# A change to a kernel

A Trainium2 kernel in Tile. Each change is traced through the code before it is run; then its result is given, and at the end why.

## The inputs

From the reference program:

~~~python
D_MODEL = 1024
BATCH = 1
SEQ = 512
DEPTH = 2
GRID_W = 64
CTX_LEN = 256
HEAD_DIM = 64
SCALE = HEAD_DIM ** -0.5
ROPE_HALF = HEAD_DIM // 2
ROPE_FREQS = HEAD_DIM // 4
ROPE_THETA = 10000.0
Q_BLOCK = 128
A_HEADS = 8
A_KV_HEADS = 2
B_HEADS = 8
B_KV_HEADS = 2
WINDOW = 128
C_HEADS = 8
NA_ROWS = 8
NA_COLS = 16
D_HEADS = 8
DECAY_LORA = 64
ICLR_LORA = 64
GATE_LORA = 128
GN_EPS = 64e-5
RMS_EPS = 1e-6
NEG_INF = -1e30
FFN_HIDDEN = -(-8 * D_MODEL // (3 * 256)) * 256
A_Q = A_HEADS * HEAD_DIM
A_KV = A_KV_HEADS * HEAD_DIM
B_Q = B_HEADS * HEAD_DIM
B_KV = B_KV_HEADS * HEAD_DIM
C_W = C_HEADS * HEAD_DIM
D_W = D_HEADS * HEAD_DIM
EVEN_WIDTHS = (A_Q, A_KV, A_KV, B_Q, B_KV, B_KV)
EVEN_IN = A_Q + 2 * A_KV + B_Q + 2 * B_KV
EVEN_MIX = A_Q + B_Q
D_SHIFT_W = 3 * D_W + DECAY_LORA + ICLR_LORA + GATE_LORA
ODD_IN = 3 * C_W + D_SHIFT_W
ODD_MIX = C_W + D_W
N_EVEN = (DEPTH + 1) // 2
N_ODD = DEPTH // 2
_first_inputs = first_inputs
_narrow_inputs = first_inputs
N_MOD = 6
def setup_inputs(seed=0):
    out = dict(first_inputs(seed))
    for name, value in second_inputs(seed + 1).items():
        if name != "x":
            out[name + "_2"] = value
    return out
def setup_inputs(seed=0):
    import zlib
    import numpy as np
    out = dict(_drawn_inputs(seed))
    spreads = {}
    factors = {'rpb_c': 3.354, 'ln_x_b': 2.758, 'norm_g_2': 3.632, 'ssd_conv_b_2': 7.589, 'ssd_d_2': 8.0}
    for name, (base, spread) in spreads.items():
        noise = np.random.default_rng([zlib.crc32(name.encode()), seed]).standard_normal(out[name].shape)
        drawn = base * np.exp(spread * noise) if base else spread * noise
        out[name] = jnp.asarray(drawn.astype(out[name].dtype))
    for name, factor in factors.items():
        out[name] = (out[name] * factor).astype(out[name].dtype)
    return out
~~~

## The kernel

This version passes the check below. Parts that the changes do not touch are left out, as marked.

~~~python
from contextlib import ExitStack
import numpy as np
import concourse.bacc as bacc
import concourse.bass as bass
import concourse.tile as tile
from concourse import bass_utils, mybir
F32 = mybir.dt.float32
F32R = mybir.dt.float32r
AF = mybir.ActivationFunctionType
ALU = mybir.AluOpType
AX = mybir.AxisListType
PSUM = bass.MemoryType.PSUM
P = 128
D = 1024
# ... lines 15 to 35 left out
def _consts():
# ... lines 37 to 66 left out
    return [{k: c[k] for k in ks.split()} for ks in
# ... lines 68 to 116 left out
def pack(i):
# ... lines 118 to 167 left out
    k_, v_, lr_, q_, r_, u_, g_ = np.split(w, [256, 768, 800, 1056, 1568, 2080], axis=1)
# ... lines 169 to 186 left out
    vs["cb"] = _cols(a["ssd_conv_b_2"][0])
# ... lines 188 to 202 left out
    after = iter(())
# ... lines 204 to 220 left out
    run(base)
class Prog:
    def pool(self, es, name, bufs, side="left", **k):
        return es.enter_context(self.tc.tile_pool(name=name, bufs=bufs, side=side, reuse_waits="tile", **k))
    def __init__(self, tc, aps, off, es):
        self.tc, self.nc, self.a = tc, tc.nc, aps
        nc = self.nc
        self.big = self.pool(es, "big", 1)
        self.off, self.at = off, {}
        for n in ("vecs", "consts"):
# ... lines 231 to 237 stand in the diff
        t0, n = seg
        return self.x[TX][:, k, t0 - TX:t0 - TX + n] if t0 >= TX else self.x[0][:, k, t0:t0 + n]
    def load_c(self, name, pool):
        t = pool.tile(list(self.a[name].shape), F32, name=name)
        self.nc.sync.dma_start(out=t, in_=self.a[name])
        for k, (o, n) in self.off[name].items():
            self.at[k] = t[:, o:o + n]
    def v(self, name):
        return self.at[name]
    c = v
    def bank(self, n=512, rows=P):
        return self.ps.tile([P, 512], F32, tag="mm", name="mm")[:rows, :n]
    def bank2(self):
        return self.ps2.tile([P, 1024], F32, tag="s2", name="s2")
    def psum(self, es, **bufs):
        self.ps = self.pool(es, "ps", bufs["mm"], space=PSUM)
        if "s2" in bufs:
            self.ps2 = self.pool(es, "ps2", bufs["s2"], space=PSUM)
        if "tp" in bufs:
            self.pst = self.pool(es, "pst", bufs["tp"], space=PSUM)
    def weights(self, side):
        self.wes = ExitStack()
        self.wp = self.pool(self.wes, "wp", 2, side)
    def sbuf(self, es, side="left"):
# ... lines 262 to 277 stand in the diff
        whi, wlo = w
        for k in range(kt):
            s, e = k == 0, k == kt - 1
            for o, (ah, al) in zip(outs, acts):
                nc.tensor.matmul(o, whi(k), ah(k), start=s, stop=False)
            for o, (ah, al) in zip(outs, acts):
                nc.tensor.matmul(o, whi(k), al(k), start=False, stop=False)
            for o, (ah, al) in zip(outs, acts):
                nc.tensor.matmul(o, wlo(k), ah(k), start=False, stop=e)
    def dense(self, dr, kt, act, segs):
        hi, lo = self.load_w(dr, kt)
# ... lines 289 to 349 left out
    def mod_dots(self, blk, l, out, pool):
# ... lines 351 to 354 left out
        cb = pool.tile([P, 2, D], F32, name="cb")
        nc.sync.dma_start(out=cb, in_=self.a[f"cv_{blk}"].rearrange("i d -> (i d)").partition_broadcast(P))
# ... lines 357 to 361 left out
        def step(n):
            if n == 0:
                load(0)
                self.tc.keep_in_program_order(nc.scalar.activation(out=cb, in_=cb, func=AF.Silu))
            for j in (2 * n, 2 * n + 1):
                load(j + 1)
                w = loaded.pop(j)
                for i in range(2):
                    t = pool.tile([P, D], F32, tag="wdot", name="wdot")
                    dot = nc.vector.scalar_tensor_tensor(out=t, in0=w, scalar=1.0, in1=cb[:, i], op0=ALU.mult, op1=ALU.mult,
# ... lines 372 to 374 left out
            nc.vector.tensor_tensor(out=o, in0=o, in1=bm[:, 2 * n:2 * n + 2].unsqueeze(2).to_broadcast([P, 2, 2]), op=ALU.add)
        return [lambda n=n: step(n) for n in range(24)]
    def mod_chunks(self, st, out):
# ... lines 378 to 380 left out
        def step(n, bufs=None):
# ... lines 382 to 389 left out
            nc.scalar.copy(e, ps[:, 0:256])
            pt = self.bank_t()
            for j in range(2):
                nc.tensor.transpose(pt[:, 128 * j:128 * j + 128], e[:, 128 * j:128 * j + 128], self.c("ident"))
            o = out[:, 2 * n:2 * n + 2, :]
            nc.vector.tensor_reduce(out=o, in_=pt[:, 0:256].rearrange("p (j g r) -> p j r g", j=2, g=4)[:, :, 0:2, :],
                                    op=ALU.add, axis=AX.X)
            nc.vector.tensor_tensor(out=o, in0=o, in1=bm[:, 2 * n:2 * n + 2].unsqueeze(2).to_broadcast([P, 2, 2]),
                                    op=ALU.add)
        return [lambda *b, n=n: step(n, *b) for n in range(24)]
    def fill(self, n):
        for _ in range(min(n, len(self.fill_q))):
            self.fill_q.pop(0)()
    def gain(self, name, mod, i0, out=None, at=slice(0, KD)):
        g = out if out is not None else self.big.tile([P, KD, 2], F32, tag="gains", name=f"gs_{name}", bufs=2)
        self.nc.vector.scalar_tensor_tensor(out=g[:, at], in0=mod[:, i0:i0 + 8][:, at], scalar=1.0,
                                            in1=self.v(name)[:, at].unsqueeze(2).to_broadcast([P, at.stop - at.start, 2]),
# ... lines 407 to 437 left out
    def rsqrt(self, ps, n):
        nc = self.nc
        r = self.wk.tile([P, TX], F32, tag="rs", name="rs")[:, :n]
        nc.scalar.activation(out=r, in_=ps, func=AF.Ln, bias=self.c("eps"))
        nc.scalar.activation(out=r, in_=r, func=AF.Exp, scale=-0.5)
        return r
    def norm_steps(self, hi, lo, segs, gs, mod, i_sh, cm=False, rstd=None, by_seg=True):
# ... lines 445 to 454 left out
    def norm_tile(self, hi, lo, k, seg, r, base, gs, mod, i_sh, cm):
# ... lines 456 to 467 left out
        nc.scalar.activation(out=h, in_=t, func=AF.Identity, bias=sh)
        nc.vector.scalar_tensor_tensor(out=pv(lo[:, k, at]), in0=t, scalar=sh, in1=h.bitcast(F32), op0=ALU.add, op1=ALU.subtract)
    def final(self, name, out=None):
        nc = self.nc
        with ExitStack() as es:
            self.psum(es, mm=2)
# ... lines 474 to 489 left out
    def squares(self, m, segs, pss):
# ... lines 491 to 496 left out
        for acc, g, pss in todo:
            for seg, ps in zip(segs, pss):
                at = acc[:, seg[0]:seg[0] + seg[1]]
                nc.scalar.activation(out=ps if m else at, in_=self.xs(m, seg), func=AF.Square, scale=g)
# ... lines 501 to 506 left out
    def folded(self, gs):
# ... lines 508 to 514 left out
        def rstd(seg):
# ... lines 516 to 524 left out
            nc.scalar.activation(out=la, in_=ps[0], func=AF.Ln, bias=self.c("eps"))
            nc.scalar.activation(out=w, in_=la, func=AF.Exp, scale=-1.0)
            nc.vector.tensor_tensor(out=w, in0=w, in1=ps[1], op=ALU.mult)
            nc.scalar.activation(out=w, in_=w, func=AF.Ln, bias=self.c("eps"))
            nc.vector.tensor_tensor(out=w, in0=w, in1=la, op=ALU.add)
            nc.scalar.activation(out=w, in_=w, func=AF.Exp, scale=-0.5)
            nc.scalar.activation(out=r, in_=la, func=AF.Exp, scale=-0.5)
# ... lines 532 to 539 left out
    def ffn(self, blk, l, mod, gs, segs, first, last, ahead=None):
# ... lines 541 to 544 left out
        with ExitStack() as es:
            self.psum(es, mm=8)
# ... lines 547 to 555 left out
            if ahead:
                self.fill_q = self.mod_dots(*ahead, hp)
            j0 = 0
            for nj in (8, 7, 7):
                ah = hp.tile([P, 8, nt], F32R, tag="ah", name="ah")
                al = hp.tile([P, 8, nt], F32R, tag="al", name="al")
                for j in range(nj):
# ... lines 563 to 567 left out
                    for (t0, n), g_, u_ in zip(loc if j0 + j else first, pg, pu):
# ... lines 569 to 571 left out
                        self.split(ah[:, j, t0:t0 + n], al[:, j, t0:t0 + n], g)
# ... lines 573 to 582 left out
            assert not self.fill_q
# ... lines 584 to 597 left out
    def evac(self, out, pss, segs):
        for ps, (t0, n) in zip(pss, segs):
            self.nc.scalar.copy(out[:, t0:t0 + n], ps)
# ... lines 601 to 610 left out
    def stack_q(self, src, pool, n=T):
        nc = self.nc
        res = []
        for h in range(2):
            a, b = 64 * h, 64 - 64 * h
            st = pool.tile([P, n], F32R, tag=f"qst{h}", name="qst")
            nc.scalar.copy(st[a:a + 64, :n], src[a:a + 64, :n])
            nc.vector.tensor_tensor(out=st[b:b + 64, :n], in0=src[a:a + 64, :n], in1=st[a:a + 64, :n].bitcast(F32),
                                    op=ALU.subtract)
            res.append(st)
        return res
    def stack_k(self, src, h, pool, n=T, tag="kst"):
        nc = self.nc
        a, b = 64 * h, 64 - 64 * h
        hi = pool.tile([P, T], F32R, tag=f"{tag}h{h}", name="ksth")
        lo = pool.tile([P, T], F32R, tag=f"{tag}l{h}", name="kstl")
        s = src[a:a + 64, :n]
        nc.scalar.copy(hi[a:a + 64, :n], s)
        nc.scalar.copy(hi[b:b + 64, :n], s)
        for o in (a, b):
            nc.vector.tensor_tensor(out=lo[o:o + 64, :n], in0=s, in1=hi[a:a + 64, :n].bitcast(F32), op=ALU.subtract)
# ... lines 632 to 634 left out
        hi, lo = kst
# ... lines 636 to 641 left out
    def softmax(self, S, n, pool, scale, sink=None):
        nc = self.nc
        st = pool.tile([P, 4], F32, tag="st", name="st", bufs=8)
        m, nm, l, e = (st[:, i:i + 1] for i in range(4))
        nc.vector.tensor_reduce(out=m, in_=S, op=ALU.max, axis=AX.X)
        if sink is None:
            nc.vector.tensor_scalar(out=nm, in0=m, scalar1=-scale, scalar2=None, op0=ALU.mult)
        else:
            nc.vector.tensor_scalar(out=nm, in0=m, scalar1=-scale, scalar2=sink[1], op0=ALU.mult, op1=ALU.min)
            nc.scalar.activation(out=e, in_=sink[0], func=AF.Exp, bias=nm)
        p = pool.tile([P, T], F32, tag="p", name="p", bufs=3)[:, :n]
        nc.scalar.activation(out=p, in_=S, func=AF.Exp, bias=nm, scale=scale, accum_out=l)
# ... lines 654 to 658 left out
    def attend(self, units, keys, first, third, pool, background, n=12):
# ... lines 660 to 662 left out
        for i in range(nu + 3):
# ... lines 664 to 670 left out
            if 0 <= v < nu:
                u, p = pend.pop(0)
                pt, halves = self.transpose_p(p, keys(u) * P, pool, v)
# ... lines 674 to 681 left out
            if 0 <= v < nu:
                pts.append(pt)
# ... lines 684 to 687 left out
    def transpose_p(self, p, n, pool, eng):
        kt = n // P
        pt = pool.tile([P, 6, P], F32, tag="pt", name="pt", bufs=3)[:, :kt]
        return pt, self.transpose_steps(p, kt, pt, eng)
    def transpose_steps(self, p, kt, pt, eng):
        nc = self.nc
        for i, k0 in enumerate(range(0, kt, 3)):
# ... lines 695 to 698 left out
            src = ps[:, :w * P].rearrange("p (k q) -> p k q", q=P)
            if (eng + i) % 2 == 0:
                nc.scalar.copy(pt[:, k0:k0 + w], src)
            else:
                nc.vector.tensor_copy(pt[:, k0:k0 + w], src)
# ... lines 704 to 709 left out
    def even(self, mod, gs, begin):
        nc, a = self.nc, self.a
        segs = (SEG_X, SEG_C)
        with ExitStack() as es:
            pool = lambda name, bufs: self.pool(es, name, bufs)
            e2 = ExitStack()
            self.psum(e2, mm=2, s2=2, tp=1)
            psy = self.pool(e2, "psy", 1, space=PSUM)
# ... lines 718 to 750 left out
            def done_v(hf, pv):
                v = ep.tile([P, T], F32, tag="qn", name="v")
                yield from self.evac(v, pv, segs)
                for i in range(2):
                    pt = self.bank_t()
                    for j in range(3):
                        nc.tensor.transpose(pt[:, j * P:j * P + P], v[:, (3 * i + j) * P:(3 * i + j + 1) * P], self.c("ident"))
                    nc.vector.tensor_copy(vt[:, 3 * i:3 * i + 3, 128 * hf:128 * hf + 128], pt[:, 0:384].rearrange("p (k q) -> p k q", q=P))
# ... lines 759 to 792 left out
            def third(u, pts):
# ... lines 794 to 801 left out
                if b == nb - 1:
                    nc.scalar.copy(y[:, 4 * att + qt, half * TX:half * TX + nb * P], yp[:, :nb * P])
# ... lines 804 to 827 left out
            self.fill(len(self.fill_q))
            yh = ep.tile([P, KD, T], F32R, tag="ehi", name="yh")
            yl = ep.tile([P, KD, T], F32R, tag="elo", name="yl")
            for k in range(KD):
                for t0, n in segs:
                    self.split(yh[:, k, t0:t0 + n], yl[:, k, t0:t0 + n], y[:, k, t0:t0 + n])
            e2.close()
            self.psum(es, mm=8)
# ... lines 836 to 838 left out
    def odd(self, mod, gs):
        nc, a = self.nc, self.a
        with ExitStack() as outer:
            dp = self.pool(outer, "oddd", 1, space=bass.MemoryType.DRAM)
            R = dict(y=self.x[TX].rearrange("p k t -> p (k t)").rearrange("p (g t) -> p g t", g=4))
            with ExitStack() as es:
# ... lines 845 to 848 left out
                with ExitStack() as e2:
                    self.psum(e2, mm=2, s2=2, tp=1)
                    psy = self.pool(e2, "psy", 1, space=PSUM)
# ... lines 852 to 864 left out
                for nm, shape in (("bo", [P, 4, TX]), ("gt", [P, 4, TX]), ("r", [P, 4, TX]), ("v", [P, 4, TX]), ("k", [P, 4, T]), ("kap", [P, 4, T]), ("vtok", [T, 512])):
                    R[nm] = dp.tile(shape, F32, name=f"{nm}_d")
                with ExitStack() as e2:
                    self.psum(e2, mm=6, tp=2)
                    self.rwkv_inputs(R, hi, lo)
                    self.fill(len(self.fill_q))
            self.wes.close()
            self.wp = self.pool(outer, "wp", 3, "right")
            self.rwkv(R, mod, outer, inner)
    def neighbourhood(self, yc, hi, lo, psy):
        nc, a = self.nc, self.a
        win = a["wo_in"]
        with ExitStack() as es:
# ... lines 878 to 894 left out
            def done_v(p, po):
# ... lines 896 to 905 left out
                bias = []
# ... lines 907 to 921 left out
            def first(u):
                p, m, h = u
                kst, qst, vt, bias = ready[p]
# ... lines 925 to 953 left out
    def rwkv_inputs(self, R, hi, lo):
        nc, a = self.nc, self.a
        both = (SEG_X, SEG_C)
        with ExitStack() as es:
# ... lines 958 to 1068 left out
            def values(p):
                def done(po):
# ... lines 1071 to 1075 left out
                    for i in range(2):
                        pt = self.bank_t()
# ... lines 1078 to 1086 left out
    def rwkv(self, R, mod, outer, inner):
# ... lines 1088 to 1090 left out
        with ExitStack() as es:
# ... lines 1092 to 1125 left out
            def turn(ps, src):
                for j in range(2):
                    nc.tensor.transpose(ps[:, P * j:P * j + P], src[:, 2 * j:2 * j + 2].rearrange("p g t -> p (g t)"), ident)
# ... lines 1129 to 1133 left out
            def pre(d, i):
# ... lines 1135 to 1146 left out
                if (d, g) not in ths:
                    b0 = base(2 * g)
                    th = up.tile([P, 2, 4, P], F32, tag="th", name="th")
                    for q, rhs in ((0, R["ru"]), (1, R["ra"])):
# ... lines 1151 to 1154 left out
                        nc.scalar.activation(out=th[:, q], in_=ps.rearrange("p (q t) -> p q t", q=4), func=AF.Tanh, scale=0.5)
# ... lines 1156 to 1164 left out
                nc.vector.tensor_tensor(out=ld, in0=L, in1=ld, op=ALU.subtract)
                E = up.tile([P, 4, 2, 64], F32, tag="E", name="E", bufs=3)
                e0, e1 = E[:, :, 0], E[:, :, 1]
                nc.scalar.activation(out=e0, in_=ld, func=AF.Exp)
                nc.scalar.activation(out=em, in_=L, func=AF.Exp, scale=-1.0)
                gc = up.tile([P, 4], F32, tag="gc", name="gc", bufs=4)
                nc.scalar.activation(out=gc, in_=L[:, :, 63 if d == 0 else 0], func=AF.Exp)
# ... lines 1172 to 1174 left out
                nc.vector.scalar_tensor_tensor(out=kd, in0=av, scalar=-1.0,
                                               in1=self.v("k_a").unsqueeze(2).to_broadcast([P, 4, 64]),
# ... lines 1177 to 1185 left out
                if isx:
                    nc.scalar.activation(out=e1, in_=L, func=AF.Exp)
# ... lines 1188 to 1194 left out
                nc.scalar.copy(A, stack(ps))
# ... lines 1196 to 1199 left out
                nc.vector.tensor_tensor(out=X, in0=i64, in1=X, op=ALU.subtract)
                expand(bx, X, (nc.scalar, nc.scalar))
                yield
                def inverse_t():
# ... lines 1204 to 1206 left out
                    nc.scalar.copy(Ti, stack(ps))
# ... lines 1208 to 1215 left out
                if isx:
                    u.update(rk=bd("rk"), rb=bd("rb"))
# ... lines 1218 to 1222 left out
                    for h in range(2):
                        nc.vector.tensor_tensor(out=on(u["rb"], h), in0=ps[HALF[h]], in1=mask(d, 7)[HALF[h]], op=ALU.mult)
                yield
                if i < 11:
# ... lines 1227 to 1229 left out
                    nc.scalar.copy(u["kt"], stack(ps))
# ... lines 1231 to 1234 left out
                    nc.scalar.copy(u["bt"], ps)
                yield
                for l in range(1, 6):
# ... lines 1238 to 1249 left out
                    nc.vector.tensor_tensor(out=blk(X), in0=blk(X), in1=blk(stack(pd)), op=ALU.subtract)
                    if l < 5:
                        for h in range(2):
                            nc.scalar.copy(blk(on(bx, h)), blk(X[HALF[h]]))
# ... lines 1254 to 1271 left out
            def serial(d, i):
# ... lines 1273 to 1279 left out
                nc.scalar.activation(out=on(r1, 0), in_=stack(p1)[HALF[0]], func=AF.Copy, scale=-1.0)
# ... lines 1281 to 1285 left out
                nc.scalar.copy(un, stack(p2))
                yield
                if i < 11:
# ... lines 1289 to 1296 left out
                    gcb = u["gc"].unsqueeze(2).to_broadcast([P, 4, 64])
# ... lines 1298 to 1305 left out
                if isx:
                    py = pb()
                    prod(py, (N, u["b1"]), (u["vs"], u["rk"]), (un, u["rb"]))
                    c = ci - 4
                    yy = y[:, :, 64 * c:64 * c + 64]
                    if (c < 4) == (d == 0):
                        nc.scalar.copy(yy, stack(py))
# ... lines 1313 to 1319 left out
            def others():
                yh, yl = parts()
                for k in range(4):
                    t = self.wp.tile([P, 4, P], F32, tag="w", name="yck").rearrange("p k t -> p (k t)")
                    nc.sync.dma_start(out=t, in_=R["yc"][:, k])
                    self.split(yh[:, k], yl[:, k], t)
                    yield
                yield from self.odd_out(0, yh, yl, mod)
            def readout(cols, yh, yl):
                of = lambda t_: t_.rearrange("p (n t) -> p n t", t=P)[:, cols]
                for g in range(4):
                    bo, gt, rs, sq = (sm(nm).rearrange("p (n q) t -> p n (q t)", n=2) for nm in ("kx", "kk", "L", "em"))
# ... lines 1332 to 1340 left out
                    nc.scalar.activation(out=rs, in_=pv, func=AF.Ln, bias=self.c("gneps"))
                    nc.scalar.activation(out=rs, in_=rs, func=AF.Exp, scale=-0.5)
# ... lines 1343 to 1345 left out
                    self.split(of(yh[:, g]), of(yl[:, g]), rs)
# ... lines 1347 to 1367 left out
        with ExitStack() as es:
            self.psum(es, mm=8)
# ... lines 1370 to 1379 left out
    def two_halves(self, name, m, k0):
        w = self.load_w(self.a[name][m:m + 2][:, :, k0:k0 + 4].rearrange("m p k n -> p m k n"), KD, split=2)
# ... lines 1382 to 1399 left out
    def ab(self, mod, gs):
        nc, a = self.nc, self.a
        segs = (SEG_X, SEG_C)
        with ExitStack() as es:
            gp = self.pool(es, "abg", 1)
            t = lambda shape, nm, dt=F32: gp.tile([P] + shape, dt, name=nm)
# ... lines 1406 to 1408 left out
            with ExitStack() as e2:
                self.psum(e2, mm=6, tp=2)
                hp = self.pool(e2, "abh", 1, "right")
# ... lines 1412 to 1434 left out
                def plain(j, dst, scale=1.0):
                    def done(po):
                        for o, (t0, n) in zip(po, segs):
                            nc.scalar.activation(out=dst[:, t0:t0 + n], in_=o, func=AF.Copy, scale=scale)
                        yield
                    return dense(j, done)
                with ExitStack() as e3:
# ... lines 1442 to 1449 left out
                    def values(h):
                        def done(po):
                            v = mp.tile([P, T], F32, tag="gu", name="gv", bufs=2)
                            for o, (t0, n) in zip(po, segs):
                                nc.scalar.copy(v[:, t0:t0 + n], o)
                            for _ in range(3):
                                yield
                            for i in range(2):
                                pt = self.bank_t()
                                for j in range(3):
                                    nc.tensor.transpose(pt[:, j * P:j * P + P], v[:, (3 * i + j) * P:(3 * i + j + 1) * P],
                                                        self.c("ident"))
                                nc.vector.tensor_copy(G["vt"][:, 3 * i:3 * i + 3, h], pt[:, 0:384].rearrange("p (k q) -> p k q", q=P))
                                yield
                        return dense(12 + h, done)
                    def norm_v():
                        st = mp.tile([P, 6, 6], F32, name="bst")
                        mv = mp.tile([P, 6, 2], F32, name="bmv")
                        for i in range(6):
                            pt = self.bank_t()
                            for j in range(4):
                                nc.tensor.transpose(pt[:, j * P:j * P + P], gf[:, j, i * P:i * P + P], self.c("ident"))
                            nc.vector.bn_stats(out=st[:, i], in_=pt)
                            nc.vector.bn_aggr(out=mv[:, i], in_=st[:, i])
                            nc.scalar.copy(vn[:, i], pt)
# ... lines 1475 to 1477 left out
                        nc.scalar.activation(out=rs, in_=rs, func=AF.Ln, bias=self.c("eps"))
                        nc.scalar.activation(out=rs, in_=rs, func=AF.Exp, scale=-0.5)
                        for i in range(6):
                            nc.vector.tensor_scalar(out=vn[:, i], in0=vn[:, i], scalar1=mv[:, i, 0:1], scalar2=mv[:, i, 1:2],
                                                    op0=ALU.subtract, op1=ALU.mult)
                            nc.gpsimd.tensor_tensor(out=vn[:, i], in0=vn[:, i], in1=vng, op=ALU.mult)
                            yield
                    def gated(g):
                        def done(po):
# ... lines 1487 to 1489 left out
                            for t0, n in segs:
# ... lines 1491 to 1496 left out
                                nc.vector.tensor_tensor(out=by(s), in0=by(ps),
                                                        in1=spb[:, g].unsqueeze(1).to_broadcast([P, n // P, P]), op=ALU.add)
                                nc.vector.tensor_tensor(out=s, in0=s, in1=u[:, t0:t0 + n], op=ALU.mult)
                                self.split(yh[:, g, t0:t0 + n], yl[:, g, t0:t0 + n], s)
# ... lines 1501 to 1514 left out
            with ExitStack() as e2:
                self.psum(e2, mm=3, tp=3)
                gla["rest"](e2)
                weave(self.out_half("wa_out", 4, (yh, yl), segs, mod), gla["work"](), 0.8)
            self.psum(es, mm=6, tp=2)
# ... lines 1520 to 1522 left out
            for k in range(4):
                for t0, n in segs:
                    self.split(zh[:, k, t0:t0 + n], zl[:, k, t0:t0 + n], G["r"][:, k, t0:t0 + n])
            run(self.out_half("wa_out", 0, (zh, zl), segs, mod, True, 0, KD - 2))
            self.last_pair(self.two_halves("wa_out", KD - 2, 0), 4, (zh, zl), segs, mod, 16)
    def gla_tools(self, G, U, es):
# ... lines 1529 to 1535 left out
        ch = lambda t_: t_.rearrange("p (c t) -> p c t", t=64)
        pools = {0: self.pool(es, "glu0", 1)}
        def prep(p):
            if p == 0:
                self.lnexp()
            for d in range(2):
                gb = self.v("gateb")[:, 2 * d + p:2 * d + p + 1]
                t_ = lambda nm: up.tile([P, T], F32, tag=nm, name=nm)
                e, m, b = t_("e"), t_("m"), t_("b")
                for t0, n in segs:
# ... lines 1546 to 1548 left out
                    nc.scalar.activation(out=e[:, at], in_=ps, func=AF.Abs, bias=gb)
                    nc.vector.tensor_scalar(out=m[:, at], in0=ps, scalar1=gb, scalar2=0.0, op0=ALU.add, op1=ALU.min)
                yield
                nc.scalar.activation(out=e, in_=e, func=AF.Exp, scale=-1.0)
                nc.scalar.activation(out=e, in_=e, func=AF.Ln, bias=1.0)
                nc.vector.tensor_tensor(out=m, in0=m, in1=e, op=ALU.subtract)
                rv = (lambda t_: t_) if d == 0 else (lambda t_: t_[:, ::-1])
                nc.vector.tensor_tensor_scan(out=rv(b), data0=self.c("scan"), data1=rv(m), initial=0.0, op0=ALU.mult, op1=ALU.add)
                last = ch(b)[:, :, 63 if d == 0 else 0]
                yield
                u = {nm: pools[p].tile([P] + shape, F32, name=f"{nm}{d}{p}")
                     for nm, shape in (("qd", [T]), ("kn", [T]), ("kt", [6, P]), ("gl", [12]))}
                nc.scalar.activation(out=u["gl"], in_=last, func=AF.Exp, scale=1.0 / 16)
                nc.vector.tensor_tensor(out=ch(m), in0=last.unsqueeze(2).to_broadcast([P, 12, 64]), in1=ch(b), op=ALU.subtract)
                nc.scalar.activation(out=m, in_=m, func=AF.Exp, scale=1.0 / 16)
                nc.scalar.activation(out=u["kn"], in_=b, func=AF.Exp, scale=-1.0 / 16)
# ... lines 1565 to 1567 left out
                nc.scalar.activation(out=u["qd"], in_=b, func=AF.Exp, scale=1.0 / 16)
                nc.vector.tensor_tensor(out=u["qd"], in0=u["qd"], in1=G["q"][:, p], op=ALU.mult)
                yield
                for i in range(2):
                    pt = self.bank_t()
                    for j in range(3):
                        nc.tensor.transpose(pt[:, j * P:j * P + P], m[:, (3 * i + j) * P:(3 * i + j + 1) * P], ident)
                    nc.scalar.copy(u["kt"][:, 3 * i:3 * i + 3], pt[:, 0:384].rearrange("p (k q) -> p k q", q=P))
                    yield
                U[d, p] = u
        def rest(e2):
            pools[1] = self.pool(e2, "glu1", 1)
            pools["s"] = self.pool(e2, "gls", 1)
            pools["t"] = self.pool(e2, "glt", 2)
            pools["ps"] = self.pool(e2, "gps", 2, space=PSUM)
# ... lines 1583 to 1606 left out
        def group(i0, p):
            tp = pools["t"]
            chunks = [(i, e) for i in range(2) for e in range(2)]
            parts = []
            for h in range(2):
# ... lines 1612 to 1619 left out
                s2 = tp.tile([P, 2, 2, 64], F32, tag=f"s2{h}", name="s2")
                nc.vector.tensor_tensor(out=s2, in0=ps, op=ALU.mult,
                                        in1=self.c("tri").rearrange("p (d l) -> p d l", d=2).unsqueeze(2).to_broadcast([P, 2, 2, 64]))
# ... lines 1623 to 1646 left out
            sq = tp.tile([P, 2, 2, P], F32, tag="osq", name="osq")
            st = tp.tile([P, 4], F32, tag="ost", name="ost")
# ... lines 1649 to 1651 left out
            nc.scalar.activation(out=st, in_=st, func=AF.Ln, scale=1.0 / P, bias=self.c("eps"))
            nc.scalar.activation(out=st, in_=st, func=AF.Exp, scale=-0.5)
            for h, po in enumerate(pos):
                nc.vector.tensor_tensor(out=sq[:, h], in0=po, in1=st[:, 2 * h:2 * h + 2].unsqueeze(2).to_broadcast([P, 2, P]),
# ... lines 1656 to 1659 left out
            pt = self.bank_t()
            for h in range(2):
                for i in range(2):
                    nc.tensor.transpose(pt[:, (2 * h + i) * P:(2 * h + i + 1) * P], sq[:, h, i], ident)
            for h in range(2):
                hd = 2 * p + h
                y = G["r"][:, hd, i0 * P:i0 * P + 256]
                nc.vector.scalar_tensor_tensor(out=y, in0=pt[:, 256 * h:256 * h + 256], scalar=self.v("glag")[:, hd:hd + 1], in1=y,
# ... lines 1668 to 1690 left out
    def ssd_dt(self, n, ps, tmp, pool, Z):
# ... lines 1692 to 1694 left out
        nc.scalar.copy(raw, ps)
        yield
        pt = self.bank_t()
        for c in range(nk):
            nc.tensor.transpose(pt[:, c * P:c * P + P], raw[:, c * P:c * P + P], self.c("ident"))
        t_ = lambda nm: pool.tile([P, nk, 64], F32, name=nm)
        row = lambda nm: self.v(nm).unsqueeze(1).to_broadcast([P, nk, 64])
# ... lines 1702 to 1704 left out
        nc.vector.tensor_tensor(out=z, in0=pt[:, :n].rearrange("p (c j) -> p c j", c=nk)[:, :, 0:64], in1=row("dtb"), op=ALU.add)
        nc.scalar.activation(out=e, in_=z, func=AF.Abs)
        nc.scalar.activation(out=e, in_=e, func=AF.Exp, scale=-1.0)
        ea = pool.tile([P, 64], F32, name="eal")
        nc.scalar.activation(out=ea, in_=self.v("alog"), func=AF.Exp)
# ... lines 1710 to 1720 left out
        nc.vector.scalar_tensor_tensor(out=dta, in0=dt, scalar=-1.0, in1=ea.unsqueeze(1).to_broadcast([P, nk, 64]),
                                       op0=ALU.mult, op1=ALU.mult)
        yield
        yield
        Z.update(dt=dt, ac=t_("ac"), dtw=t_("dtw"), ed=t_("ed"))
        for nm, m0, m1 in (("dtw", "su", "sl"), ("ed", "ones", "ones"), ("ac", "tu", "tl")):
            ps = self.bank_t()
            for c in range(nk):
                for d, m in ((0, m0), (1, m1)):
                    o = 64 * c + 32 * d
                    nc.tensor.matmul(ps[:, o:o + 32], self.c(m), dta[:, c, 32 * d:32 * d + 32], start=True, stop=True)
            src = ps[:, :64 * nk].rearrange("p (c j) -> p c j", c=nk)
            if nm == "ac":
                nc.scalar.copy(Z[nm], src)
            else:
                nc.scalar.activation(out=Z[nm], in_=src, func=AF.Exp, scale=float(D) if nm == "ed" else 1.0)
            yield
        nc.vector.tensor_tensor(out=Z["dtw"], in0=Z["dtw"], in1=dt, op=ALU.mult)
        pt = self.bank_t()
# ... lines 1740 to 1746 stand in the diff
        nc = self.nc
        w = lambda t: self.v("cw")[:, 24 * t + j:24 * t + j + 1]
        pc = bufs[self.nconv % 2]
        self.nconv += 1
        nc.scalar.copy(pc[:, 2:n + 2], ps)
        acc = pool.tile([P, n], F32, tag="cva", name="cva", bufs=2)
        nc.scalar.activation(out=acc, in_=ps, func=AF.Identity, scale=w(2), bias=self.v("cb")[:, j:j + 1])
        for t in (0, 1, 3, 4):
            nc.vector.scalar_tensor_tensor(out=acc, in0=pc[:, t:t + n], scalar=w(t), in1=acc, op0=ALU.mult, op1=ALU.add)
        th = pc[:, 2:n + 2]
        nc.scalar.activation(out=th, in_=acc, func=AF.Tanh)
        nc.vector.scalar_tensor_tensor(out=dst, in0=th, scalar=1.0, in1=acc, op0=ALU.add, op1=ALU.mult)
    def ssd_part(self, n, hi, lo, sp, R):
# ... lines 1760 to 1768 left out
        hb = lambda nm, c, d, g: R[nm][:, c, 32 * d + 8 * g:32 * d + 8 * g + 8].unsqueeze(2).to_broadcast([P, 8, 64])
        tl = lambda nm, shape, bufs: sp.tile([P] + shape, F32, tag=nm, name=nm, bufs=bufs)
        def dense(j, done):
            return self.dense_steps(a["ws_in"][j], KD, (hi, lo), ((0, n),), lambda po: done(po[0]))
        def tokens(src, dst):
            pt = self.bank_t()
            for c in range(nk):
                nc.tensor.transpose(pt[:, c * P:c * P + P], src[:, c * P:c * P + P], self.c("ident"))
            nc.scalar.copy(dst, pt[:, :n].rearrange("p (c j) -> p c j", c=nk))
        def prep(g, r):
            def feature(nm, j):
                def done(ps):
                    r[nm] = tl(nm, [n], 1 if nm == "B" else 2)
                    self.ssd_conv(j, ps, n, sp, cbuf, r[nm])
                    yield
                    if nm == "B":
# ... lines 1785 to 1789 left out
            def inner(i):
                def done(ps):
# ... lines 1792 to 1800 left out
                    if full:
                        nc.scalar.activation(out=x, in_=x, func=AF.Copy, scale=self.v("dskip")[:, 4 * g + i:4 * g + i + 1])
# ... lines 1803 to 1812 left out
        def state(r, c, old, dst, psum, xw):
            ps = psum()
            nc.tensor.matmul(ps, r["Bt"][:, c], xw, start=True, stop=True)
            if old is None:
                nc.scalar.copy(dst, ps)
# ... lines 1818 to 1820 left out
    def ssd(self, mod, gs):
        nc, a = self.nc, self.a
        zbuf = self.x[TX].rearrange("p k t -> p (k t)").rearrange("p (i t) -> p i t", i=4)
        with ExitStack() as es:
            dp = self.pool(es, "ssdd", 1, space=bass.MemoryType.DRAM)
            states = dp.tile([2, 4, P, 512], F32, name="sst")
            acd = dp.tile([4, 64, P], F32, name="acd")
            hp = self.pool(es, "ssdh", 1)
            self.load_c("c_ssd", hp)
            self.load_c("v_ssd", hp)
            for nm in ("cw", "cb"):
                nc.vector.tensor_scalar(out=self.v(nm), in0=self.v(nm), scalar1=0.5, scalar2=None, op0=ALU.mult)
            hi = hp.tile([P, KD, TX], F32R, name="shi")
# ... lines 1834 to 1840 stand in the diff
                run(self.norm_steps(chi, clo, (SEG_C,), gs, mod, 0))
# ... lines 1842 to 1847 stand in the diff
        R = {}
        psg = self.pool(es, "psseg", 2, space=PSUM)
        dense, prep, weigh, decay, state, tl = self.ssd_part(TC, hi, lo, sp, R)
        tmp = sp.tile([P, 4, TC], F32, name="dtmp")
        dts = dense(24, lambda ps: self.ssd_dt(TC, ps, tmp, sp, R))
        rs = [{} for _ in range(4)]
        run(chain([dts] + prep(0, rs[0])))
        psum = lambda: psg.tile([P, 512], F32, tag="seg", name="seg")
        for g in range(4):
            def work():
                for d in range(2):
# ... lines 1859 to 1861 left out
                    state(rs[g], d, None, S, psum, xw[0])
# ... lines 1863 to 1865 left out
                    state(rs[g], 1 - d, old, S2, psum, xw[1])
# ... lines 1867 to 1871 left out
    def ssd_tokens(self, hi, lo, states, acd, zbuf, mod, es):
# ... lines 1873 to 1875 left out
        self.psum(es, mm=2, tp=2)
        psg = self.pool(es, "psseg", 2, space=PSUM)
        psy = self.pool(es, "psy", 2, space=PSUM)
        psum = lambda: psg.tile([P, 512], F32, tag="seg", name="seg")
        R = dict(acd=acd)
# ... lines 1881 to 1885 left out
        def zs(g):
            def one(i):
                def done(ps):
                    z = zbuf[:, i]
                    nc.scalar.activation(out=z, in_=ps, func=AF.Tanh, scale=0.5)
# ... lines 1891 to 1908 left out
        def tail(g, r, t0, n):
# ... lines 1910 to 1924 left out
            nc.scalar.activation(out=q, in_=ps, func=AF.Ln, scale=float(D // 512), bias=self.c("eps"))
            nc.scalar.activation(out=q, in_=q, func=AF.Exp, scale=-0.5)
# ... lines 1927 to 1929 left out
            for i in range(4):
# ... lines 1931 to 1933 left out
                nc.scalar.copy(h, y[:, i])
                nc.vector.tensor_tensor(out=r["yl"][:, i, tt], in0=y[:, i], in1=h.bitcast(F32), op=ALU.subtract)
            yield
        def math(g, r, before, first):
# ... lines 1938 to 1941 left out
            ps = psum()
# ... lines 1943 to 1945 left out
            cb = []
            for d, m in ((0, "tu"), (1, "tl")):
                t_ = tl(f"cb{d}", [nk, P], 1)
                nc.vector.tensor_tensor(out=t_, in0=ps.rearrange("p (c t) -> p c t", c=nk),
                                        in1=self.c(m).unsqueeze(1).to_broadcast([P, nk, P]), op=ALU.mult)
                cb.append(t_)
            units = [(c if d == 0 else nk - 1 - c, d) for c in range(nk) for d in range(2)]
            loaded, made = {}, {}
            def load(u):
                c, d = u
                rb = tl("rb", [8, P], 3)
                j0 = 32 * d + 8 * g
                nc.sync.dma_start(out=rb, in_=acd[c, j0:j0 + 8].rearrange("j t -> (j t)").partition_broadcast(P))
                loaded[u] = rb
            def elementwise(u):
# ... lines 1961 to 1972 stand in the diff
                x = tl("xdt", [512], 2)
                hb = R["dt"][:, c, 32 * d + 8 * g:32 * d + 8 * g + 8].unsqueeze(2).to_broadcast([P, 8, 64])
                nc.gpsimd.tensor_tensor(out=v8(x), in0=v8(r["xt"][:, c]), in1=hb, op=ALU.mult)
                made[u] = rb, ch, x
            yield
            yield from before
            load(units[0])
            load(units[1])
            elementwise(units[0])
            yield
            yield
            for i, u in enumerate(units):
# ... lines 1985 to 1994 left out
                M, ch, x = made.pop(u)
                y = psy.tile([P, 4, P], F32, tag="y", name="y")
                for q in range(4):
                    for w, rhs in ((x, M), (S[d], ch)):
# ... lines 1999 to 2004 left out
                if more:
                    S2 = tl(f"S{d}", [512], 2)
                    state(r, c, old, S2, psum, xw)
# ... lines 2008 to 2016 left out
        before = iter(())
# ... lines 2018 to 2024 left out
def program(tc, aps, off, parts=("L0", "L1", "M0", "M1")):
    nc = tc.nc
    with ExitStack() as es:
# ... lines 2028 to 2035 left out
        def gains(blk, l):
            if (blk, l) not in mods:
                with ExitStack() as e2:
                    K.sbuf(e2)
                    K.fill_q = K.mod_dots(*ahead(blk, l), K.pool(e2, "dots", 1))
# ... lines 2041 to 2043 left out
        if "L0" in parts:
            mod = K.big.tile([P, 48, 2], F32, tag="mod", name="mod_1_0", bufs=2)
            g1 = K.big.tile([P, KD, 2], F32, tag="gains", name="gs_first", bufs=2)
            def begin(pool):
                K.fill_q = K.mod_chunks(K.mod_start(pool), mod)
                first = [K.fill_q[j + 4 * i] for j in range(4) for i in range(2)]
                del K.fill_q[:8]
# ... lines 2051 to 2097 left out
~~~

## The check

Each version is built for the chip and then run in the instruction-level simulator with its race detector on. The run must end, and the outputs must be finite and agree with the reference within bounds. A version can fail by a data race, a semaphore race, a deadlock, NaN or inf, wrong values, a read of memory that it has not written, or a refusal by the build. The simulator fills memory that was never written with NaN and refuses most reads of bytes that still belong to an earlier tile. Tile gives a tile its slot at its first write; tiles of one tag take their slots in the order in which the code first writes them, while other ready work may be reordered; a deadlock over slots is found when the kernel is built. The race detector takes semaphore waits and drains, with what follows from them, as order. Queue order serves between TensorE's matmuls and transposes, except in the row-tile case below; on another engine it does not order a compute instruction's write after an earlier compute instruction's read, whatever the distance. It also counts as data races, when nothing orders them, two engines on one PSUM bank and 32-partition quadrant, reads included; two matmuls from different row tiles of one tiling mode into one bank and quadrant; and two Pool instructions in which different Q7 cores both read or both write the same 16 partitions, the cores being counted from each operand's start partition. A wait on an engine's compute instruction covers its earlier compute instructions. Most reads of SBUF or PSUM bytes last written under another tensor's name are refused, padding included.

## Change 1, to the kernel above

~~~diff
--- before.py
+++ after.py
@@ -231,7 +231,7 @@
             self.load_c(n, self.big)
         xx = self.big.tile([P, KD * T], F32, name="x")
         self.x = {0: xx[:, :KD * TX].rearrange("p (k t) -> p k t", k=KD), TX: xx[:, KD * TX:].rearrange("p (k t) -> p k t", k=KD)}
-        self.fill_q = []
+        self.fill_q, self.weight_engine = [], nc.vector
         self.acc = self.big.tile([P, T], F32, name="acc")
         self.summed, self.fold = set(), None
     def xs(self, k, seg):
@@ -262,16 +262,16 @@
         self.wk = self.pool(es, "wk", 2, side)
     def bank_t(self):
         return self.pst.tile([P, 512], F32, tag="tp", name="tp")
-    def split(self, hi, lo, src):
+    def split(self, hi, lo, src, engine=None):
         self.nc.scalar.copy(hi, src)
-        self.nc.vector.tensor_tensor(out=lo, in0=src, in1=hi.bitcast(F32), op=ALU.subtract)
+        (engine or self.nc.vector).tensor_tensor(out=lo, in0=src, in1=hi.bitcast(F32), op=ALU.subtract)
     def load_w(self, dr, kt, n=P, split=1):
         nc = self.nc
         w = self.wp.tile([P, kt, n], F32, tag="w", name="w")
         nc.sync.dma_start(out=w if split == 1 else w.rearrange("p (m k) n -> p m k n", m=split), in_=dr)
         hi = self.wp.tile([P, kt, n], F32R, tag="whi", name="whi")
         lo = self.wp.tile([P, kt, n], F32R, tag="wlo", name="wlo")
-        self.split(hi, lo, w)
+        self.split(hi, lo, w, self.weight_engine)
         return hi, lo
     def mm3(self, outs, w, acts, kt):
         nc = self.nc
@@ -1740,7 +1740,7 @@
         for c in range(nk):
             nc.tensor.transpose(pt[0:64, c * P:c * P + P], Z["ac"][:, c], self.c("ident"))
         act = tmp[0:64, 0]
-        nc.vector.tensor_copy(act, pt[0:64, :n])
+        nc.vector.tensor_scalar(out=act, in0=pt[0:64, :n], scalar1=-1.0, scalar2=None, op0=ALU.mult)
         if "acd" in Z:
             nc.sync.dma_start(out=Z["acd"].rearrange("c j t -> j c t"), in_=act.rearrange("j (c t) -> j c t", c=nk))
     def ssd_conv(self, j, ps, n, pool, bufs, dst):
@@ -1834,7 +1834,8 @@
             lo = hp.tile([P, KD, TX], F32R, name="slo")
             with ExitStack() as e2:
                 self.sbuf(e2)
-                self.psum(e2, mm=2, tp=2)
+                wp, self.wp = self.wp, self.pool(e2, "wpc", 4)
+                self.psum(e2, mm=4, tp=2)
                 sp = self.pool(e2, "ssdc", 1)
                 chi = sp.tile([P, KD, TC], F32R, name="chi")
                 clo = sp.tile([P, KD, TC], F32R, name="clo")
@@ -1842,6 +1843,7 @@
                 norm = self.norm_steps(hi, lo, (SEG_X,), gs, mod, 0, cm=True)
                 self.ssd_context(chi, clo, states, sp, e2, norm)
                 run(norm)
+                self.wp = wp
             self.ssd_tokens(hi, lo, states, acd, zbuf, mod, es)
     def ssd_context(self, hi, lo, states, sp, es, other):
         nc = self.nc
@@ -1961,12 +1963,11 @@
                 c, d = u
                 rb = loaded.pop(u)
                 ch = tl("ch", [8, P], 2)
-                nc.scalar.activation(out=ch, in_=rb, func=AF.Exp)
+                nc.scalar.activation(out=ch, in_=rb, func=AF.Exp, scale=-1.0)
                 for h in range(8):
                     j = 32 * d + 8 * g + h
-                    nc.vector.tensor_scalar(out=rb[:, h], in0=rb[:, h], scalar1=R["ac"][:, c, j:j + 1], scalar2=0.0,
-                                            op0=ALU.subtract, op1=ALU.min)
-                nc.scalar.activation(out=rb, in_=rb, func=AF.Exp)
+                    nc.scalar.activation(out=rb[:, h], in_=rb[:, h], func=AF.Relu, bias=R["ac"][:, c, j:j + 1])
+                nc.scalar.activation(out=rb, in_=rb, func=AF.Exp, scale=-1.0)
                 nc.vector.tensor_tensor(out=rb, in0=rb, in1=cb[d][:, c].unsqueeze(1).to_broadcast([P, 8, P]), op=ALU.mult)
                 nc.vector.tensor_tensor(out=ch, in0=ch, in1=r["C"][:, c * P:c * P + P].unsqueeze(1).to_broadcast([P, 8, P]),
                                         op=ALU.mult)
~~~

### Trace

1. The diff, hunk by hunk.
   - `__init__`: adds the attribute `self.weight_engine = nc.vector`; no buffer is touched.
   - `split`: gains `engine=None`; `load_w` passes `self.weight_engine`. Tiles `w`, `whi`, `wlo`.
   - `ssd_dt`: `act = tmp[0:64, 0]` is now written by `tensor_scalar` times -1.0 out of PSUM `pt[0:64, :n]`, tag `tp`. It feeds DRAM tile `acd`.
   - `ssd`: inside `e2`, `self.wp` becomes a new pool `wpc` with bufs=4, and `mm` goes from 2 to 4 banks.
   - `ssd`: `self.wp = wp` is restored after `run(norm)`, before `ssd_tokens`.
   - `elementwise`: `ch` becomes Exp with scale -1; eight vector subtract/min become eight ScalarE Relu with bias `R["ac"]`; the last Exp gets scale -1.

2. The split. `(engine or self.nc.vector)` resolves to `nc.vector` for every caller without an engine, and `weight_engine` is `nc.vector` in every printed line. Could the attribute be missing when `load_w` first runs? It is set in `__init__`, after the `load_c` calls, which do not use it. The emitted instructions are the same as before. No printed line reassigns it.

3. The sign in `ssd_dt`. Before, `act = ac^T`, with `ac` the cumulative decay. `Z["ac"]` itself stays positive-signed: the copy `nc.scalar.copy(Z[nm], src)` is unchanged. Now `acd[c, j, t] = -ac[t, c, j]`. The `tensor_scalar` reads 64 partitions of PSUM in fp32 and writes SBUF fp32 at partition 0; VectorE may read PSUM, and one PSUM input is used. The write of `tmp[0:64, 0]` has the same shape as before: 64 by n. For the token part n is TX = 512 and nk = 4, matching `acd = dp.tile([4, 64, P])`. The context call passes `tmp = sp.tile([P, 4, TC])` with n = 256; its `Z` is `R = {}`, so `"acd" in Z` is false and nothing reads `act` for DRAM.

4. Who else reads `act` or `acd`? `act` is a local, and `tmp` is a scratch tile passed in. The printed reader of `acd` is `load(u)`, which broadcasts `acd[c, j0:j0 + 8]` into `rb` `[P, 8, P]`. Every `rb` goes to `elementwise`. In the left-out lines 1873 to 1945 another use of `acd` cannot be seen.

5. The arithmetic in `elementwise`. Write a_t for the column value and a_s for `R["ac"][:, c, j]` on partition s.
   - Before: `ch = exp(a_t)`. Now `rb = -a_t`, and Exp with scale -1 gives exp(a_t). Same.
   - Before: `rb = min(a_t - a_s, 0)`, then exp. Now Relu(1·(-a_t) + a_s) = max(a_s - a_t, 0), and exp(-that) = exp(min(a_t - a_s, 0)). Same.
   - Trial: a_t = -5, a_s = -2. Old: min(-3, 0) = -3, exp = 0.0498. New: relu(5 - 2) = 3, exp(-3) = 0.0498. With a_t = -2, a_s = -5: old min(3, 0) = 0 gives 1; new relu(2 - 5) = 0 gives 1.
   Does any partition overflow? Relu's output is at least 0, so exp(-x) is at most 1. `ch` is bounded as before. The Relu's fused affine rounds once, as the subtraction does.

6. Operands of the Relu. Bias is `R["ac"][:, c, j:j + 1]`, a `[P, 1]` fp32 pointer in SBUF; the Trainium skill on ScalarE allows per-partition pointer bias. `in_=rb[:, h]` and `out=rb[:, h]` are `[P, 128]`, in place at equal addresses. `ac` is `[P, nk, 64]`; the last j for d = 1, g = 3, h = 7 is 32 + 24 + 7 = 63, in bounds. The skill's ScalarE page says relu appears in every table set, so the Relu between Exps needs no foreign set.

7. Ordering in `elementwise`. The chain is DMA to `rb`; Exp reads `rb` and writes `ch`; Relu overwrites `rb[:, h]`; Exp reads and writes `rb`; VectorE multiplies. The earlier Exp reads all of `rb` on ScalarE and the Relu now writes it on the same engine, where before VectorE wrote it. Does the same-engine write after read stay unordered? The race detector does not accept queue order there, but Tile tracks RAW, WAR and WAW by tile access and emits the semaphores. An in-place form, without a separate earlier reader, stands at `rsqrt`: Ln to `r`, then Exp in place on ScalarE. A WAR of a separate reader exists in the `ssd_dt` path too. No manual or `tile_critical` region covers these lines, so the dependency is Tile's to wait on.

8. PSUM in `e2` of `ssd`. The pools are `ps` with mm = 4, `pst` with tp = 2, and `psseg` with 2 from `ssd_context`. Each tile `[P, 512]` fp32 is 2048 bytes, one bank. Sum: 4 + 2 + 2 = 8 of 8 banks. Does anything else in `e2` open PSUM? `ssd_part` at 1760 to 1768 gets `sp` and no exit stack, and uses `self.bank`/`bank_t`. `norm_steps` takes no exit stack; it uses a bank through `rsqrt`'s `ps`. An outer PSUM pool would have broken `mm=8` only where one is used; `ssd_tokens` sums 2 + 2 + 2 + 2 = 8 in the passing code with `es` open, so no outer PSUM pool is alive at that level, and `e2` is closed before it. The total fits exactly.

9. SBUF for `wpc`. Per partition, one `[P, 8, 128]` fp32 tile is 4096 bytes. Tags `w`, `whi`, `wlo` at 4 bufs give 12 × 4096 = 49152 bytes, 48 KiB. The old `wp` stays allocated as well. Known neighbours: `xx` 8 × 768 × 4 = 24576; `acc` 3072; `shi`, `slo` 2 × 16384 = 32768; `chi`, `clo` 2 × 8192 = 16384; `dtmp` 4096; old `wp` with 2 bufs 24576. That is 105472, plus 49152 = 154624 bytes. Remaining of about 208 KiB (212992) is 58368 for `vecs`, `consts`, `c_ssd`, `v_ssd`, `wk`, the rest of `ssdc` (`Bt`, `xt`, conv buffers, states, `xw`) and others, such as the `mod` and `gains` tiles. `wk` with bufs 2 holds `rs` 2048 × 2 and norm scratch. Context tiles are short: n = 256 makes `cva` 1024 × 2, `xt` 2 × 512 × 4 = 4096, `S` 2048 each. The token phase has no `wpc`, `chi` or `wk`, but carries full-width tiles: `rb` 3 × 4096, `ch` 2 × 4096 and `cb` 2 × 2048, among others. The total cannot be formed from the printed lines; a refusal remains possible but is not shown.

10. Pool nesting. `wpc` is opened on `e2` after `sbuf(e2)`, side left; `sp` follows, also left; `psseg` joins `e2` later. Exit is last in, first out, so left-side stacking holds. Is a weight tile from `wpc` used after `e2` closes? `run(norm)` ends before the restore, and the context's generators are run inside `ssd_context`. If `dense_steps` loads ahead, the handle would be taken from `self.wp` at generator run time, all inside `e2`. `self.wp = wp` executes inside the `with`, before `ssd_tokens`. An early weight load made before `ssd` would come from the old pool, which is never closed here, so its bytes stay its own.

11. Slots of `mm` and `w`. With more bufs, 4 slots per tag instead of 2 relax the waits for a slot within the pool; the order in which the code first writes the tiles is unchanged. The conv path holds `ps` as before. `reuse_waits="tile"` covers the reuse of `wpc`'s bytes by later token pools, as for `ssdc`.

12. Weighing. The sign flip is consistent in all three printed places, PSUM lands at 8 banks exactly, and the pool swap is restored in time. The riskiest new access is the in-place Relu on `rb[:, h]` after the Exp that reads it; Tile's tracked dependency closes it. The leftover doubt is SBUF space for 49152 more bytes in the context phase. The forecast is a pass.

Verdict before the run: it passes the check (chance of passing: 84 in 100).

### Result

The version passed the check.

## Why change 1 passed

A near version produced NaN or inf:

~~~text
NonfiniteError: dt.float32@rb_29765_set:[[1024, 128], [1, 128]]_acted has 4384 nonfinite elements, 26.7578125%
~~~

From that version to this one (the hunks that bear on the fault; 5 others are left out):

~~~diff
--- before.py
+++ after.py
@@ -1732,5 +1732,5 @@
             src = ps[:, :64 * nk].rearrange("p (c j) -> p c j", c=nk)
             if nm == "ac":
-                nc.scalar.activation(out=Z[nm], in_=src, func=AF.Copy, scale=-1.0)
+                nc.scalar.copy(Z[nm], src)
             else:
                 nc.scalar.activation(out=Z[nm], in_=src, func=AF.Exp, scale=float(D) if nm == "ed" else 1.0)
@@ -1741,5 +1741,5 @@
             nc.tensor.transpose(pt[0:64, c * P:c * P + P], Z["ac"][:, c], self.c("ident"))
         act = tmp[0:64, 0]
-        nc.vector.tensor_copy(act, pt[0:64, :n])
+        nc.vector.tensor_scalar(out=act, in0=pt[0:64, :n], scalar1=-1.0, scalar2=None, op0=ALU.mult)
         if "acd" in Z:
             nc.sync.dma_start(out=Z["acd"].rearrange("c j t -> j c t"), in_=act.rearrange("j (c t) -> j c t", c=nk))
@@ -1965,7 +1967,7 @@
                 for h in range(8):
                     j = 32 * d + 8 * g + h
-                    nc.scalar.activation(out=rb[:, h], in_=rb[:, h], func=AF.Exp, scale=-1.0, bias=R["ac"][:, c, j:j + 1])
-                nc.vector.scalar_tensor_tensor(out=rb, in0=rb, scalar=1.0, op0=ALU.min, op1=ALU.mult,
-                                               in1=cb[d][:, c].unsqueeze(1).to_broadcast([P, 8, P]))
+                    nc.scalar.activation(out=rb[:, h], in_=rb[:, h], func=AF.Relu, bias=R["ac"][:, c, j:j + 1])
+                nc.scalar.activation(out=rb, in_=rb, func=AF.Exp, scale=-1.0)
+                nc.vector.tensor_tensor(out=rb, in0=rb, in1=cb[d][:, c].unsqueeze(1).to_broadcast([P, 8, P]), op=ALU.mult)
                 nc.vector.tensor_tensor(out=ch, in0=ch, in1=r["C"][:, c * P:c * P + P].unsqueeze(1).to_broadcast([P, 8, P]),
                                         op=ALU.mult)
~~~

The easiest place to break is the decay factor in `elementwise`. On the side of the triangle that `cb[d]` masks to zero, a_t - a_s is positive and can be large. `func=AF.Relu, bias=R["ac"][:, c, j:j + 1]` gives max(a_s - a_t, 0), so `activation(out=rb, in_=rb, func=AF.Exp, scale=-1.0)` never exceeds 1.

The near version stored the negated sum in `Z["ac"]` with `scale=-1.0`, and `tensor_copy` carried it to `act`. Its Exp, with `scale=-1.0` and that bias, therefore computed exp(a_t - a_s) unclamped. The cap, `op0=ALU.min` with 1.0, came only after the Exp. The message names `rb` with `_acted`, and 4384 is 26.7578125% of 16384 = 128 × 128, the size of one `rb[:, h]` written by one such activation. That points to Exp overflow on that side, likely inf.

The deciding rule is the check's: NaN or inf on the way fails, even where a later `min` would hide it. On a chip the later `min` might have capped an inf at 1; not run.

The sign stays consistent: `Z["ac"]` holds the sum un-negated again, `act` is negated by `scalar1=-1.0`, and the `ch` Exp undoes it with `scale=-1.0`.

The trace in hindsight. Step 5 decided it: it asked about overflow, showed that Relu's output is at least 0 and bounded the Exp by 1. Step 12 ranked the in-place Relu's ordering as the riskiest access; the near run shows that the numeric clamp deserved that place, though step 5 had closed it.

Recounted: 4 + 2 + 2 = 8 banks, 12 × 4096 = 49152, 105472 + 49152 = 154624, and 212992 - 154624 = 58368 all hold.

Steps 4, 8, 9 and 10 leaned on lines left out: other uses of `acd`, PSUM use in `norm_steps`, the `wp` that is alive during `ssd`, and the weight loads of `dense_steps`. The result settles the open SBUF space doubt of step 9 and the bank total.

To carry over. When a masked decay factor is moved between engines or its sign is flipped, check on the masked side that the clamp acts on the exponent before the Exp, since a `min` after it comes too late for a check on intermediate values. Then follow the sign through every reader of the stored sum.
